# A change to a kernel

A Trainium2 kernel in raw Bass. Each change is traced through the code before it is run; then its result is given, and at the end why.

## The inputs

From the reference program:

~~~python
D_MODEL = 1024
BATCH = 1
SEQ = 512
DEPTH = 1
CHUNK = 64
N_MEM = 256
EPS = 1e-6
ROPE_THETA = 10000.0
NEG = -1e30
A_HEADS = 4
A_DK = 64
A_DV = 2 * A_DK
A_QK_W = A_HEADS * 2 * A_DK
A_WIDTH = A_HEADS * A_DV
Q_BLOCK = 128
B_HEADS = 8
B_DH = 64
B_WIDTH = B_HEADS * B_DH
B_LEFT_CHUNKS = 8
B_MAX_REL = 256
X_HEADS = 4
X_DH = D_MODEL // X_HEADS
D_FF = -(-(8 * D_MODEL) // (3 * 256)) * 256
OFF_QA = 0
OFF_KA = OFF_QA + A_QK_W
OFF_VA = OFF_KA + A_QK_W
OFF_QB = OFF_VA + A_WIDTH
OFF_KB = OFF_QB + B_WIDTH
OFF_VB = OFF_KB + B_WIDTH
OFF_GA = OFF_VB + B_WIDTH
OFF_GB = OFF_GA + D_MODEL
IN_COLS = OFF_GB + D_MODEL
GRID_W = 64
CTX_LEN = 256
D_HYENA = 512
D_GLA = D_MODEL - D_HYENA
GLA_HEADS = 4
GLA_DK = D_GLA // 2
GLA_DV = D_GLA
GLA_HEAD_DK = GLA_DK // GLA_HEADS
GLA_HEAD_DV = GLA_DV // GLA_HEADS
GATE_RANK = 16
GATE_NORMALIZER = 16.0
GLA_CHUNK = 64
SHORT_CONV = 3
FILTER_EMB = 33
FILTER_BANDS = (FILTER_EMB - 1) // 2
FILTER_HIDDEN = 64
FAST_DECAY_PCT = 0.3
def setup_inputs(seed=0):
    out = dict(first_inputs(seed))
    for name, value in second_inputs(seed + 1).items():
        if name != "x":
            out[name + "_2"] = value
    return out
def setup_inputs(seed=0):
    import zlib
    import numpy as np
    out = dict(_drawn_inputs(seed))
    spreads = {}
    factors = {'lam_k1': 3.595,
     'lam_q2': 3.807,
     'rel_bias': 8.0,
     'norm_cross_g': 8.0,
     'norm_mem_g': 6.595,
     'ctx_2': 3.68,
     'c_ctx_2': 4.791,
     'conv_b_2': 3.777,
     'gk_b_fwd_2': 8.0,
     'gk_w_bwd_2': 3.787,
     'gk_b_bwd_2': 8.0,
     'gla_norm_2': 8.0,
     'norm_ffn_g': 5.65,
     'norm_mlp_2': 3.799}
    for name, (base, spread) in spreads.items():
        noise = np.random.default_rng([zlib.crc32(name.encode()), seed]).standard_normal(out[name].shape)
        drawn = base * np.exp(spread * noise) if base else spread * noise
        out[name] = __import__('jax').numpy.asarray(drawn.astype(out[name].dtype))
    for name, factor in factors.items():
        out[name] = (out[name] * factor).astype(out[name].dtype)
    return out
~~~

## The kernel

This version passes the check below. Parts that the changes do not touch are left out, as marked.

~~~python
import collections
from contextlib import ExitStack
import concourse.bass as bass
import numpy as np
from concourse import mybir
ALU = mybir.AluOpType
ACT = mybir.ActivationFunctionType
AX = mybir.AxisListType
F32 = mybir.dt.float32
F32R = mybir.dt.float32r
P = 128
D = 1024
DT = D // P
S = 512
# ... lines 15 to 21 left out
B_HEADS, B_DH = 8, 64
X_HEADS = 4
D_FF = 2816
FT = D_FF // P
# ... lines 26 to 32 left out
RANK = 16
# ... lines 34 to 41 left out
HYP_FIRST = (4, 8, 5, 9, 6, 10, 7, 11, 0, 1)
HYP_LAST = (2, 3)
WEAVE = ([("hyp", i) for i in HYP_FIRST] + [("uu", 0), ("uu", 4), ("hyp", 2), ("uu", 1), ("uu", 5), ("hyp", 3)]
# ... lines 45 to 50 stand in the diff
            ("subln_g", 1), ("gla_norm_2", 1), ("hyena_bias_2", 4), ("gk_b_fwd_2", 2),
            ("gk_b_bwd_2", 2), ("c_2", 8), ("c_ctx_2", 8), ("b_ada_2", 48), ("conv_w_2", 36),
            ("conv_b_2", 12)]
VEC_AT, _at = {}, 0
for _name, _n in VEC_ROWS:
    VEC_AT[_name] = _at
# ... lines 57 to 59 left out
class Stage:
    def __init__(self, name, n, kt, source, ring=(0, 1, 2)):
        self.name, self.n, self.kt, self.source, self.ring = name, n, kt, source, ring
class Unit:
    def __init__(self, stage, i, u):
        self.stage, self.i, self.u = stage, i, u
        self.slot, self.turn = u % SLOTS, u // SLOTS
        self.out = self.bank = self.free = None
class Own:
    def __init__(self, eng, sem):
        self.eng, self.sem, self.n = eng, sem, 0
    def mark(self, ins):
        ins.then_inc(self.sem, 1)
        self.n += 1
    def settle(self):
        self.eng.wait_ge(self.sem, self.n)
    def step(self, ins):
        self.mark(ins)
        self.settle()
def build(nc, t, out):
    ctx = ExitStack()
    with ctx:
        top = [16896]
        def place(name, shape, dt=F32, at=None):
            size = int(np.prod(shape[1:])) * 4
            if at is None:
                at = top[0]
                top[0] += (size + 31) // 32 * 32
            assert at + size <= 229344, (name, at + size)
            return nc.alloc_sbuf_tensor_at(name, shape, dt, offset=at)
        def sem(name):
            return ctx.enter_context(nc.semaphore(name))
        raw = [place(f"raw{i}", [P, SLAB_KT, P]) for i in range(SLOTS)]
        WH = [place(f"WH{i}", [P, SLAB_KT, P], F32R) for i in range(SLOTS)]
        WL = [place(f"WL{i}", [P, SLAB_KT, P], F32R) for i in range(SLOTS)]
# ... lines 95 to 100 left out
        r = place("r", [P, S])
        acc = place("acc", [P, S])
        tmp = [place(f"tmp{i}", [P, S]) for i in range(4)]
        ident = place("ident", [P, P])
        ones = place("ones", [P, P])
        swap = place("swap", [P, P])
# ... lines 107 to 113 stand in the diff
        tiny = place("tiny", [P, 16])
        warm = place("warm", [P, 1])
        tok_r = place("tok_r", [P, 12])
        head_r4 = place("head_r4", [P, G_HEADS, ST])
        nrm = place("nrm", [P, HT])
        gate_w = place("gate_w", [2 * RANK, 2, 256])
        Z = (top[0] + 511) // 512 * 512
        def z(name, kb, shape, dt=F32):
            return place(name, shape, dt, at=Z + int(kb * 1024))
        def hz(name, kb, shape, dt=F32):
            return place(name, shape, dt, at=h_at + int(kb * 1024))
# ... lines 125 to 130 left out
        gates = z("gates", 48, [P, 2 * DT, S])
        tok = z("tok", 48, [P, ST, D])
        rope = z("rope", 64, [P, 2, S])
# ... lines 134 to 141 stand in the diff
        pA = [z(f"pA{i}", 64 + 4 * i, [P, 2, S]) for i in range(4)]
        attB = [z(f"attB{i}", kb, [P, ST, S]) for i, kb in enumerate((8, 32))]
        pB = [z(f"pB{i}", 96 + 2 * i, [P, S]) for i in range(4)]
# ... lines 145 to 160 left out
        oH = z("oH", 0, [P, DT, S], F32R)
        oL = z("oL", 16, [P, DT, S], F32R)
# ... lines 163 to 226 left out
        yH = hz("yH", 0, [P, DT, S], F32R)
        yL = hz("yL", 16, [P, DT, S], F32R)
        mH = [z(f"mH{i}", 32 * i, [P, DT, S], F32R) for i in range(2)]
        mL = [z(f"mL{i}", 32 * i + 16, [P, DT, S], F32R) for i in range(2)]
        final = z("final", 64, [P, ST, D])
# ... lines 232 to 238 stand in the diff
            v = w.rearrange("(k p) n -> p k n", p=P)[:, k0:k0 + kt, :]
            return lambda i: v[:, :, (i + c0) * P:(i + c0 + 1) * P]
# ... lines 241 to 243 left out
        w_ada = t["w_ada_2"][0].rearrange("(k p) n -> p k n", p=P)
        w_ckv = t["w_ckv"][0]
        gu = t["w_gate_up"][0].rearrange("(k p) n -> p k n", p=P)
# ... lines 247 to 251 left out
        stages = [
# ... lines 253 to 255 left out
            Stage("qkb", 8, DT, columns(w_in, c0=12), (0, 1)),
            Stage("gate", 16, DT, columns(w_in, c0=24), (0, 1)),
            Stage("up", 16, 4, pairs(up_a, up_b)),
            Stage("out", 8, DT, columns(t["w_out"][0])),
            Stage("mk", 8, DT, columns(w_ckv)),
            Stage("mv", 8, DT, columns(w_ckv, c0=8)),
# ... lines 262 to 268 stand in the diff
            Stage("sa", 5, 4, columns(t["k_dft"], kt=4)),
            Stage("sb", 4, 4, columns(t["k_dft"], kt=4, c0=4)),
            Stage("qp", 2, DT, columns(w_in2, c0=12)),
            Stage("ogp", 4, DT, columns(w_in2, c0=20)),
            Stage("grp", 1, DT, lambda i: gates_slab),
            Stage("kp", 2, DT, columns(w_in2, c0=14)),
# ... lines 275 to 279 left out
        ] + [Stage(f"m1_{q}", 8, DT, columns(w_m1, c0=8 * q)) for q in (0, 1)] + [
            Stage("m2_0", 8, DT, columns(w_m2, 0)),
            Stage("m1_2", 8, DT, columns(w_m1, c0=16)),
            Stage("m2_1", 8, DT, columns(w_m2, 8)),
            Stage("m1_3", 8, DT, columns(w_m1, c0=24)),
            Stage("m2_2", 8, DT, columns(w_m2, 16)),
            Stage("m2_3", 8, DT, columns(w_m2, 24)),
        ]
# ... lines 288 to 315 stand in the diff
            return at[name, 0].out
        width = lambda s_: 2 * RANK if s_.name == "grp" else P
        slab_in = [sem(f"slab_in{i}") for i in range(SLOTS)]
        high_done = sem("high_done")
        low_done = sem("low_done")
        unit_done = sem("unit_done")
        bank_free = sem("bank_free")
        res = {n: sem("res_" + n) for n in
               ("up", "out", "co", "gu", "dn2", "wo", "m1", "m2_3")}
        tok_in, const_in, vec_in, tables_in, rel_in = (
            sem(n) for n in ("tok_in", "const_in", "vec_in", "tables_in", "rel_in"))
        vec_t, vec_ok, x_t, x_sq, x_c, x_acc, stat_sum, stat_v, stat_r = (
            sem(n) for n in ("vec_t", "vec_ok", "x_t", "x_sq", "x_c", "x_acc", "stat_sum",
                             "stat_v", "stat_r"))
        row_kept = sem("row_kept")
        silu_c, rel_ok, rel_out, rel_back, rel_mm, bias_ok = (
# ... lines 332 to 343 stand in the diff
            sem(n) for n in ("y_ok", "silu_done", "mem_in", "own_v", "own_a", "mod_ok"))
        ctx_in, gla_in, filt_in = (sem(n) for n in ("ctx_in", "gla_in", "filt_in"))
        og_h, yc_ok, yc_h = (sem(n) for n in ("og_h", "yc_ok", "yc_h"))
        h_ok, y_high, head_n = sem("h_ok"), sem("y_high"), sem("head_n")
        mix_high, mem_high, sum_ok, mg_high, o_high, prod_ok, f_high, m_high = (
            sem(n) for n in ("mix_high", "mem_high", "sum_ok", "mg_high", "o_high", "prod_ok", "f_high", "m_high"))
        res_high = {n: sem("high_" + n) for n in ("out", "co")}
        res_sq = {n: sem("square_" + n) for n in ("out", "co", "dn2", "wo", "m2_3")}
        md_t, md_h, md_ok = (sem(n) for n in ("md_t", "md_h", "md_ok"))
        g_mm, g_y, g_ln, g_cum, g_ex, g_arg, g_qk, g_done = (
            sem("gla_" + n) for n in ("mm", "y", "ln", "cum", "ex", "arg", "qk", "done"))
        kend_mm, kend_kept, state_mm, state_ok, fb_mm, att_ok, o_mm, o_sq = (
            sem(n) for n in ("kend_mm", "kend_kept", "state_mm", "state_ok", "fb_mm", "att_ok", "o_mm", "o_sq"))
        gh_v, gh_r, gh_scaled, gh_turned, gh_y = (sem("gla_head_" + n) for n in ("v", "r", "scaled", "turned", "y"))
        f_mm, f_arg, f_sin, f_out = (sem("filt_" + n) for n in ("mm", "arg", "sin", "out"))
        ab_done, ab_sq, ab_h, ab_l, nsum_ok, nrm_mm, nrm_v, nrm_r = (
            sem(n) for n in ("ab_done", "ab_sq", "ab_h", "ab_l", "nsum_ok", "nrm_mm", "nrm_v", "nrm_r"))
        x_ok, x_moved, conv_t, tok_rr, rr_mm = (sem(n) for n in ("x_ok", "x_moved", "conv_t", "tok_rr", "rr_mm"))
        w_ok, wt_mm, wt_h, wt_l, y_t, y_h, y_l, yt_mm, y2_ok = (
            sem(n) for n in ("w_ok", "wt_mm", "wt_h", "wt_l", "y_t", "y_h", "y_l", "yt_mm", "y2_ok"))
        fin_h, fin_t, fin_c, fin_out = (sem(n) for n in ("fin_h", "fin_t", "fin_c", "fin_out"))
# ... lines 365 to 372 stand in the diff
        A_ITEMS, B_ITEMS, C_ITEMS = A_HEADS * ST, B_HEADS * ST, X_HEADS * ST
        AB = A_ITEMS + B_ITEMS
        HEAD_STEPS = (22, 26, 30, 34)
        STEPS = AB + 4
        def item(g):
# ... lines 378 to 383 stand in the diff
            k = with_half.index(g)
            return fill_units[k // 2], k % 2
        def cross_half(s_):
            return (at["cq", 3 + s_ // 2], s_ % 2) if s_ < 10 else (None, 0)
        FILL = [(at[name, i], p) for name, i in WEAVE for p in ((0, 1) if name == "hyp" else (None,))]
# ... lines 389 to 391 left out
        def ended_at(s_):
            un, part = FILL[s_ - 1] if 0 < s_ <= len(FILL) else (None, 0)
# ... lines 394 to 397 left out
        def _(sp):
            sp.dma_start(ident[:], t["k_square"][0]).then_inc(tok_in, 16)
            sp.dma_start(tok[:], t["x"][0].rearrange("(t p) d -> p t d", p=P)).then_inc(tok_in, 16)
            for k, dst in enumerate((swap, anti)):
                sp.dma_start(dst[:], t["k_square"][1 + k]).then_inc(const_in, 16)
            sp.dma_start(rel_ext[:, 0:REL], t["rel_bias"][0]).then_inc(rel_in, 16)
            for name, n in VEC_ROWS:
                c = VEC_AT[name]
# ... lines 406 to 408 left out
                    src = src.rearrange("a b -> (a b)") if len(src.shape) == 2 else src.rearrange("a b c -> (a b c)")
                sp.dma_start(vecload[c:c + n, side, :], src.rearrange("(n p) -> n p", p=P)).then_inc(vec_in, 16)
# ... lines 411 to 423 stand in the diff
                sp.dma_start(gate_w[d * RANK:(d + 1) * RANK, d, :], t[name][0]).then_inc(gla_in, 16)
            load(first_u("gate"), at["up", 3].u)
            sp.wait_ge(unit_done, first_u("up"))
            sp.dma_start(memtok[:], t["mem"][0].rearrange("(t p) d -> p t d", p=P)).then_inc(mem_in, 16)
            load(at["up", 3].u, at["cq", 3].u)
            sp.wait_ge(bank_free, first_out("cq"))
            sp.dma_start(ctxtok[:], t["ctx_2"][0].rearrange("(t p) d -> p t d", p=P)).then_inc(ctx_in, 16)
            load(at["cq", 3].u, first_u("kp"))
            sp.wait_ge(md_ok, 2 * DT)
            sp.dma_start(masks[:], t["k_square"][3:5].rearrange("k p c -> p k c")).then_inc(gla_in, 16)
            sp.dma_start(reset[:], t["k_reset"]).then_inc(gla_in, 16)
            load(first_u("kp"), len(U_))
            for tt in (2, 0, 3, 1):
                if tt < 2:
                    sp.wait_ge(fin_dve, tt + 1)
                else:
                    sp.wait_ge(fin_act, tt - 1)
                sp.dma_start(out[0][tt * P:(tt + 1) * P, :], final[:, tt, :]).then_inc(fin_out, 16)
            sp.wait_ge(fin_out, 64)
        @block.gpsimd
        def _(pool):
# ... lines 445 to 450 left out
            for un in U_:
                s_, n = un.stage, width(un.stage)
                pool.wait_ge(high_done, un.u + 1)
                pool.tensor_tensor(WL[un.slot][:, 0:s_.kt, 0:n], raw[un.slot][:, 0:s_.kt, 0:n],
                                   WH[un.slot][:, 0:s_.kt, 0:n].bitcast(F32),
                                   ALU.subtract).then_inc(low_done, 1)
        @block.scalar
        def _(act):
            own = Own(act, own_a)
            act.wait_ge(const_in, CONSTS_IN)
            def high(u):
                if u >= len(U_):
                    return
                un = U_[u]
                act.wait_ge(slab_in[un.slot], un.turn * 16 + 16)
                if u >= SLOTS:
                    act.wait_ge(unit_done, u - SLOTS + 1)
                s_, n = un.stage, width(un.stage)
                act.activation(WH[un.slot][:, 0:s_.kt, 0:n], raw[un.slot][:, 0:s_.kt, 0:n],
                               ACT.Copy).then_inc(high_done, 1)
# ... lines 471 to 532 left out
            def exp_ab(g):
                kind, n = item(g)
# ... lines 535 to 547 left out
            def keep_ab(m):
                kind, n = item(m)
# ... lines 550 to 555 left out
                dst = (attA if kind == "a" else attB)[h % 2]
# ... lines 557 to 559 left out
            for g in range(STEPS):
                if g < AB:
                    exp_ab(g)
                un, part = half_at(g)
# ... lines 564 to 604 left out
            def exp_c(n):
                act.wait_ge(maxed["c"], n + 1)
                if n >= 4:
                    act.wait_ge(turned["c"], n - 3)
                k = 2 * (n % 4)
                act.activation(pC[n % 4][:], bank(3 + n % 3, MEM), ACT.Exp, bias=tiny[:, k:k + 1], scale=1.0 / 16,
                               accum_out=tiny[:, 8 + k:9 + k]).then_inc(exped["c"], 1)
            def keep_c(m):
                h, qt = m // ST, m % ST
                act.wait_ge(turned["c"], m + 1)
                if h >= 2:
                    act.wait_ge(pv_done["c"], h - 1)
                act.activation(pcT[h % 2][:, :, qt * P:(qt + 1) * P],
                               bank(7, MEM).rearrange("p (t c) -> p t c", c=P), ACT.Copy).then_inc(kept["c"], 1)
            def high_c(h):
                act.wait_ge(pv_done["c"], h + 1)
# ... lines 621 to 625 left out
            for s_ in range(C_ITEMS + 2):
                if s_ < C_ITEMS:
                    exp_c(s_)
                un, part = cross_half(s_)
# ... lines 630 to 635 left out
            high_c(X_HEADS - 1)
            def context(un):
                squared(un, g="norm_ffn_g")
                prep_tile(MEM, 16, un.i, ctxT[:, un.i, :], ctx_sq)
# ... lines 640 to 654 stand in the diff
                if i % 2 == 0:
                    act.wait_ge(bank_free, un.out + 1)
                    act.activation(tmp[i // 2 % 3][:], tmp[i // 2 % 3][:], ACT.Silu).then_inc(silu_done, 1)
# ... lines 658 to 665 stand in the diff
                    act.dma_start(zT[:], t["k_z"]).then_inc(filt_in, 16)
                    act.dma_start(fw[0:EMB, 0, :], t["filt_w1_2"][0]).then_inc(filt_in, 16)
                    act.dma_start(fw[:, 1, :], t["filt_w2_2"][0]).then_inc(filt_in, 16)
                    act.dma_start(fw[:, 2, :], t["filt_w3_2"][0]).then_inc(filt_in, 16)
                    for k, name in enumerate(("filt_b1_2", "filt_b2_2", "filt_b3_2", "filt_freq_2")):
                        act.dma_start(fvec[:, k:k + 1], t[name].rearrange("a p -> p a")).then_inc(filt_in, 16)
# ... lines 672 to 687 stand in the diff
                    act.wait_ge(ab_done, tt + 1)
                    for j in range(2):
                        ins = act.activation(abH[:, j, tt, :], ab[j][:], ACT.Copy)
# ... lines 691 to 702 left out
            def keep_spec(un, dst, m=P):
                high(un.u + SLOTS)
                act.activation(dst, bank(un.bank, S, m), ACT.Copy).then_inc(bank_free, 1)
# ... lines 706 to 756 left out
            def conv_middle(un):
# ... lines 758 to 763 left out
                dst = x0c[:, tile, :] if tile < 4 else wk[:, tile - 4, :] if tile < 8 else tmp[2 + tile % 2][:]
# ... lines 765 to 855 left out
        def _(pe):
# ... lines 857 to 878 left out
            def unit(un, rh, rl, n=S, m=P, extra=None):
# ... lines 880 to 882 left out
                for dst, rh_, rl_, n_ in [(bank(un.bank, n, m), rh, rl, n)] + ([extra(un)] if extra else []):
                    k, kt = 0, un.stage.kt
# ... lines 885 to 913 left out
            def opening(name, rh, rl, order, ready, group):
                first = [at[name, j] for j in range(group)]
# ... lines 916 to 980 left out
            def score_ab(g):
                kind, n = item(g)
# ... lines 983 to 985 left out
                if kind == "a":
                    if n >= 2:
                        pe.wait_ge(exped["ab"], g - 1)
                    for c in range(2):
                        rows = slice(64 * c, 64 * c + 64)
                        ins = pe.matmul(ps[:, 3 + 2 * (n % 2) + c, 0:nk], qA[rows, h, q], kA[rows, h, 0:nk],
                                        start=True, stop=True)
                else:
# ... lines 994 to 997 left out
                    rows = slice(64 * (h % 2), 64 * (h % 2) + 64)
# ... lines 999 to 1001 left out
            def turn_ab(m):
                kind, n = item(m)
# ... lines 1004 to 1010 left out
            def weigh_ab(head):
                pe.wait_ge(kept["ab"], ST * (head + 1))
                if head < A_HEADS:
# ... lines 1014 to 1016 left out
                    v, c, rows, src = vA, slice(h * P, (h + 1) * P), slice(0, P), attA[h % 2]
                else:
# ... lines 1019 to 1023 left out
                    v, c, rows, src = vB, slice(h * B_DH, (h + 1) * B_DH), slice(64 * (h % 2), 64 * (h % 2) + 64), attB[h % 2]
# ... lines 1025 to 1031 left out
            for g in range(STEPS):
# ... lines 1033 to 1046 left out
                un, part = half_at(g)
# ... lines 1048 to 1073 left out
            def score_c(n):
                h, q = n // ST, slice(n % ST * P, (n % ST + 1) * P)
                if n >= 3:
                    pe.wait_ge(exped["c"], n - 2)
# ... lines 1078 to 1082 left out
                ins.then_inc(scored["c"], 1)
            def turn_c(m):
                pe.wait_ge(normed["c"], m + 1)
                if m:
                    pe.wait_ge(kept["c"], m)
                for b in range(2):
                    ins = pe.transpose(ps[:, 7, b * P:(b + 1) * P], pC[m % 4][:, b * P:(b + 1) * P], ident[:])
                ins.then_inc(turned["c"], 1)
# ... lines 1091 to 1097 stand in the diff
                        ins = pe.matmul(bank(b_), vc[:, b, c], pcT[h % 2][:, b, :], start=(b == 0), stop=(b == 1))
                ins.then_inc(pv_done["c"], 1)
            for i in range(3):
# ... lines 1101 to 1104 left out
            for s_ in range(C_ITEMS + 4):
                if s_ < C_ITEMS:
                    score_c(s_)
                un, part = cross_half(s_)
                if un:
# ... lines 1110 to 1122 stand in the diff
                m = s_ - 2
                if m >= ST and m % ST == 1:
# ... lines 1125 to 1133 stand in the diff
                if i < 2:
                    piece(un, oH, oL, (6, 7), 6, DT)
                else:
                    unit(un, oH, oL)
# ... lines 1138 to 1154 stand in the diff
                    pe.matmul(bank(6, S, HID), fw[0:EMB, 0, :], zT[:], start=True, stop=True).then_inc(f_mm, 1)
                else:
                    pe.wait_ge(f_sin, i)
                    pe.matmul(bank(6, S, HID), fw[:, i, :], fh[(i - 1) % 2][:], start=True, stop=True).then_inc(f_mm, 1)
            def filter_out(tt):
                pe.wait_ge(f_sin, 3)
                if tt >= 2:
                    pe.wait_ge(ab_done, tt - 1)
                for j in range(2):
# ... lines 1164 to 1182 stand in the diff
            for i in range(8):
# ... lines 1184 to 1192 stand in the diff
                unit(at["dn2", i], fH[:, 15:22], fL[:, 15:22])
                if i == 1:
# ... lines 1195 to 1217 left out
            def gate_mm(g):
                if g:
                    pe.wait_ge(g_y, g)
                else:
                    pe.wait_ge(bank_free, at["grp", 0].out + 1)
# ... lines 1223 to 1259 left out
            def states(k):
# ... lines 1261 to 1264 left out
                for half_ in range(2):
                    h = 2 * (g % 2) + half_
                    rows = slice(64 * half_, 64 * half_ + 64)
# ... lines 1268 to 1278 left out
            def scores_gla(h):
                rows = slice(64 * (h % 2), 64 * (h % 2) + 64)
# ... lines 1281 to 1291 left out
            def weigh_gla(h):
                rows = slice(64 * (h % 2), 64 * (h % 2) + 64)
# ... lines 1294 to 1375 left out
            for tt in range(ST):
                ins = pe.matmul(ps[:, 7, tt:tt + 1], acc[:, tt * P:(tt + 1) * P], ones[:, 0:1], start=True, stop=True,
                                skip_group_check=True)
            ins.then_inc(stat_sum, 1)
        @block.vector
        def _(dve):
# ... lines 1382 to 1393 left out
            def rest(src, dh, dl):
                return dve.tensor_tensor(dl, src, dh.bitcast(F32), ALU.subtract)
# ... lines 1396 to 1419 left out
            for c in range(2):
                own.step(dve.tensor_tensor(lam_parts[:, 2 * c, :], lam_parts[:, 2 * c, :], lam_parts[:, 2 * c + 1, :], ALU.mult))
                dve.reduce_sum(lam_s[:, c:c + 1], lam_parts[:, 2 * c, :], AX.X).then_inc(lam_ok, 1)
            dve.wait_ge(lam_exp, 1)
# ... lines 1424 to 1428 left out
            for i in range(9):
                if i < 8:
                    un = at["rope", i]
                    dve.wait_ge(unit_done, un.u + 1)
# ... lines 1433 to 1441 left out
            def times_r(dst, rr=r, n=S):
                def one(un):
                    dve.wait_ge(unit_done, un.u + 1)
                    dve.tensor_tensor(dst(un.i), bank(un.bank, n), rr[:, 0:n], ALU.mult).then_inc(bank_free, 1)
                return one
            def values(name, c0, rr=r, n=S):
                for i in range(st[name].n):
                    un = at[name, i]
                    dve.wait_ge(unit_done, un.u + 1)
                    if i >= 2:
# ... lines 1452 to 1460 stand in the diff
            gate_tile = times_r(lambda i: gates[:, i, :])
            def evict_ab(g):
                un, part = half_at(g)
                if part:
                    if un.stage.name == "qkb":
                        qk_tile(un)
                        return
                    if un.i == 0:
                        dve.wait_ge(pv_done["ab"], 3)
                    if un.i == 4:
                        dve.wait_ge(pv_done["ab"], 4)
                    gate_tile(un)
            def max_ab(g):
                kind, n = item(g)
                h, qt = n // ST, n % ST
                nk, k = (qt + 1) * P, 2 * (n % 4)
                dve.wait_ge(scored["ab"], g + 1)
                if kind == "a":
# ... lines 1479 to 1481 left out
                    dve.tensor_scalar(tiny[:, k:k + 2], tiny[:, k:k + 2], -(A_DK ** -0.5), None, ALU.mult).then_inc(maxed["ab"], 1)
                else:
                    if n >= 4:
                        dve.wait_ge(turned["ab"], g - 3)
# ... lines 1486 to 1489 left out
                    dve.tensor_scalar(tiny[:, k:k + 1], tiny[:, k:k + 1], -1.0, None, ALU.mult).then_inc(maxed["ab"], 1)
            def norm_ab(g):
                kind, n = item(g)
                nk, k = (n % ST + 1) * P, 2 * (n % 4)
                dve.wait_ge(exped["ab"], g + 1)
# ... lines 1495 to 1611 left out
            def max_c(n):
                k = 2 * (n % 4)
                dve.wait_ge(scored["c"], n + 1)
                own.step(dve.tensor_reduce(tiny[:, k:k + 1], bank(3 + n % 3, MEM), AX.X, ALU.max))
                dve.tensor_scalar(tiny[:, k:k + 1], tiny[:, k:k + 1], -1.0 / 16, None, ALU.mult).then_inc(maxed["c"], 1)
            def norm_c(n):
                k, p = 2 * (n % 4), pC[n % 4][:]
                dve.wait_ge(exped["c"], n + 1)
                own.step(dve.reciprocal(tiny[:, 8 + k:9 + k], tiny[:, 8 + k:9 + k]))
                dve.tensor_scalar(p, p, tiny[:, 8 + k:9 + k], None, ALU.mult).then_inc(normed["c"], 1)
            def out_c(h):
                dve.wait_ge(pv_done["c"], h + 1)
# ... lines 1624 to 1631 stand in the diff
                    max_c(s_)
                un, part = cross_half(s_ - 1) if s_ else (None, 0)
                if part:
# ... lines 1635 to 1646 left out
            for p in range(FT):
                gate_un, up_un = at["gu", 2 * p], at["gu", 2 * p + 1]
                dve.wait_ge(unit_done, gate_un.u + 1)
                dve.tensor_tensor(tmp[p % 3][:], bank(gate_un.bank), r[:], ALU.mult).then_inc(bank_free, 1)
                dve.wait_ge(unit_done, up_un.u + 1)
# ... lines 1652 to 1656 left out
                rest(tmp[3][:], fH[:, p, :], fL[:, p, :]).then_inc(res["gu"], 1)
                dve.wait_ge(res["gu"], p + 1)
# ... lines 1659 to 1671 left out
            def filter_rows(un_i):
                tt = un_i // 2
                if un_i % 2 == 0:
# ... lines 1675 to 1682 left out
                    dve.tensor_tensor(ab[1][:], hb[0][:], hb[1][:], ALU.subtract).then_inc(ab_done, 1)
# ... lines 1684 to 1694 left out
            residual("dn0", squares=False, after=filter_layer)
            own.step(dve.memset(nsum[:], 0.0))
# ... lines 1697 to 1707 stand in the diff
                own.mark(dve.scalar_tensor_tensor(gain[:, c, :], mod[:, m:m + DT, col], 1.0,
                                                  vec[:, VEC_AT[name]:VEC_AT[name] + DT], ALU.add, ALU.mult))
            own.settle()
            c = VEC_AT["norm_final_g"]
            own.step(dve.tensor_tensor(gain[:, 3, :], gain[:, 0, :], vec[:, c:c + DT], ALU.mult))
# ... lines 1713 to 1727 left out
            def modulate(n0, src, rr, n, which, shift, dh, dl):
                for k in range(DT + 1):
# ... lines 1730 to 1734 left out
                    if k >= 1:
                        q = k - 1
                        dve.wait_ge(md_h, n0 + k)
                        dve.scalar_tensor_tensor(dl[:, q, :], tmp[q % 3][:, 0:n], shift(q), dh[:, q, :].bitcast(F32),
                                                 ALU.add, ALU.subtract).then_inc(md_ok, 1)
                dve.wait_ge(md_ok, n0 + DT)
            modulate(0, x, bank(6), S, 3, lambda k: mod[:, k, 0:1], hH, hL)
            def copy_unit(name, i, dst, scale=1.0, also=None, m=P):
                un = at[name, i]
                dve.wait_ge(unit_done, un.u + 1)
# ... lines 1745 to 1826 left out
            def conv(un):
                tile, b3 = un.i, bank(un.bank).rearrange("p (r c) -> p r c", c=CHUNK)
                dst = x0c[:, tile, :] if tile < 4 else wk[:, tile - 4, :] if tile < 8 else tmp[2 + tile % 2][:]
# ... lines 1830 to 2026 left out
def kernel(**inputs):
# ... lines 2028 to 2039 left out
    outs = []
    for i, (shape, dtype) in enumerate(_OUTS):
        dt = _mybir.dt.from_np(_np.dtype(dtype))
        outs.append(nc.dram_tensor(f"out_{i}_dram", shape, dt, kind="ExternalOutput").ap())
# ... lines 2044 to 2047 left out
~~~

## The check

Each version is built for the chip and then run in the instruction-level simulator with its race detector on. The run must end, and the outputs must be finite and agree with the reference within bounds. A version can fail by a data race, a semaphore race, a deadlock, NaN or inf, wrong values, a read of memory that it has not written, or a refusal by the build. The simulator fills memory that was never written with NaN and refuses most reads of bytes that still belong to an earlier tile. The race detector takes semaphore waits and drains, with what follows from them, as order. Queue order serves between TensorE's matmuls and transposes, except in the row-tile case below; on another engine it does not order a compute instruction's write after an earlier compute instruction's read, whatever the distance. It also counts as data races, when nothing orders them, two engines on one PSUM bank and 32-partition quadrant, reads included; two matmuls from different row tiles of one tiling mode into one bank and quadrant; and two Pool instructions in which different Q7 cores both read or both write the same 16 partitions, the cores being counted from each operand's start partition. A wait on an engine's compute instruction covers its earlier compute instructions. Most reads of SBUF or PSUM bytes last written under another tensor's name are refused, padding included.

## Change 1, to the kernel above

~~~diff
--- before.py
+++ after.py
@@ -45,6 +45,7 @@
          + [("uu", i) for i in (2, 6, 3, 7)])
 STATE_ORDER = (0, 2, 1, 3)
 SLOTS = 3
+ADA_PARTS = 12
 SLAB_KT = 8
 VEC_ROWS = [("norm_mix_g", 8), ("norm_cross_g", 8), ("norm_mem_g", 8), ("norm_ffn_g", 8),
             ("norm_final_g", 8), ("norm_mix_2", 8), ("norm_mlp_2", 8), ("norm_final_2", 8),
@@ -107,7 +108,6 @@
         anti = place("anti", [P, P])
         vec = place("vec", [P, VECS])
         cS = place("cS", [P, DT, 2])
-        cR = place("cR", [P, DT, 4], F32R)
         mod = place("mod", [P, 48, 2])
         gain = place("gain", [P, 4, DT])
         lam_s = place("lam_s", [P, 8])
@@ -134,8 +134,9 @@
         vecload = z("vecload", 68, [P, 2, P])
         lam_parts = z("lam_parts", 70, [P, 4, A_DK])
         bias_t = z("bias_t", 80, [P, B_HEADS, S])
-        rows = [z(f"rows{i}", kb, [4, S]) for i, kb in enumerate((93, 89))]
-        mod_rows = hz("mod_rows", 0, [48, 4, P])
+        rows = [z(f"rows{i}", kb, [P, 256]) for i, kb in enumerate((93, 89))]
+        mod_rows = hz("mod_rows", 0, [24, 8, P])
+        ada_w = [z(f"ada_w{i}", kb, [P, DT, S]) for i, kb in enumerate((28, 72))]
         hankel = z("hankel", 0, [P, B_HEADS, S])
         rel_ext = z("rel_ext", 16, [B_HEADS, 768])
         attA = [z(f"attA{i}", 48 + 8 * i, [P, ST, S]) for i in range(2)]
@@ -232,7 +233,7 @@
         ps = ctx.enter_context(nc.psum_tensor("ps", [P, 8, S], F32))
         def bank(i, n=S, m=P):
             return ps[0:m, i, 0:n]
-        mod_dram = nc.dram_tensor("mod_rows_dram", (4, 6 * D), F32, kind="Internal")
+        mod_dram = nc.dram_tensor("mod_rows_dram", (P, 3 * D), F32, kind="Internal")
         x_dram = nc.dram_tensor("x_kept_dram", (P, DT, S), F32, kind="Internal")
         bias_dram = nc.dram_tensor("bias_ext", (B_HEADS, 768), F32, kind="Internal")
         def columns(w, k0=0, kt=DT, c0=0):
@@ -262,7 +263,6 @@
             Stage("cq", 8, DT, columns(t["w_cq"][0]), (0, 1)),
             Stage("co", 8, DT, columns(t["w_co"][0])),
             Stage("gu", 44, DT, pairs(gu[:, :, 0:D_FF], gu[:, :, D_FF:2 * D_FF])),
-            Stage("ada", 48, DT, lambda i: w_ada[:, 2 * (i % 4):2 * (i % 4) + 2, i // 4 * S:(i // 4 + 1) * S]),
             Stage("dn0", 8, 8, columns(t["w_down"][0], 0, 8)),
             Stage("dn1", 8, 7, columns(t["w_down"][0], 8, 7)),
             Stage("dn2", 8, 7, columns(t["w_down"][0], 15, 7)),
@@ -288,28 +288,21 @@
         st = {s_.name: s_ for s_ in stages}
         order = []
         for s_ in stages:
-            if s_.name in ("gu", "dn0"):
-                first = 0 if s_.name == "gu" else st["gu"].n
-                for i in range(s_.n):
-                    order.append((s_, i))
-                    if first + i < st["ada"].n:
-                        order.append((st["ada"], first + i))
-            elif s_.name == "hyp":
+            if s_.name == "hyp":
                 order += [(st[name], i) for name, i in WEAVE]
             elif s_.name == "ogp":
                 order += [(s_, 0), (s_, 1), (st["grp"], 0), (s_, 2), (s_, 3)]
-            elif s_.name not in ("ada", "uu", "grp"):
+            elif s_.name not in ("uu", "grp"):
                 order += [(s_, i) for i in range(s_.n)]
         U_ = [Unit(s_, i, u) for u, (s_, i) in enumerate(order)]
         at = {(un.stage.name, un.i): un for un in U_}
         outs, in_bank, made = 0, {}, collections.Counter()
         for un in U_:
-            if un.stage.name != "ada":
-                un.out, un.bank = outs, un.stage.ring[made[un.stage.name] % len(un.stage.ring)]
-                made[un.stage.name] += 1
-                un.free = in_bank.get(un.bank, 0)
-                outs += 1
-                in_bank[un.bank] = outs
+            un.out, un.bank = outs, un.stage.ring[made[un.stage.name] % len(un.stage.ring)]
+            made[un.stage.name] += 1
+            un.free = in_bank.get(un.bank, 0)
+            outs += 1
+            in_bank[un.bank] = outs
         def first_u(name):
             return at[name, 0].u
         def first_out(name):
@@ -332,12 +325,14 @@
             sem(n) for n in ("silu_c", "rel_ok", "rel_out", "rel_back", "rel_mm", "bias_ok"))
         rot_done, roped, v_turned, v_kept, sig_done = (
             sem(n) for n in ("rot_done", "roped", "v_turned", "v_kept", "sig_done"))
-        cond_ok, mod_in, mod_mm, lam_exp, lam_ok = (
-            sem(n) for n in ("cond_ok", "mod_in", "mod_mm", "lam_exp", "lam_ok"))
+        ada_done, mod_in, mod_mm, lam_exp, lam_ok = (
+            sem(n) for n in ("ada_done", "mod_in", "mod_mm", "lam_exp", "lam_ok"))
+        ada_in = sem("ada_in")
         row_out = [sem(f"row_out{i}") for i in range(2)]
-        scored, maxed, exped, normed, turned, kept, pv_done, pv_out = (
+        scored, maxed, exped, normed, turned, kept, pv_done = (
             {k: sem(f"{n}_{k}") for k in ("ab", "c")} for n in
-            ("scored", "maxed", "exped", "normed", "turned", "kept", "pv_done", "pv_out"))
+            ("scored", "maxed", "exped", "normed", "turned", "kept", "pv_done"))
+        pv_out = sem("pv_out")
         out_a, out_b = sem("out_a"), sem("out_b")
         head_sq, head_mm, head_v, head_r = (sem(n) for n in ("head_sq", "head_mm", "head_v", "head_r"))
         y_ok, silu_done, mem_in, own_v, own_a, mod_ok = (
@@ -365,8 +360,6 @@
         fin_dve, fin_act = sem("fin_scaled_dve"), sem("fin_scaled_act")
         STATS = ["x", "mem", "cross", "ctx", "ffn", "fin1", "mix2", "mlp2", "fin2"]
         stat_no = {n: i for i, n in enumerate(STATS)}
-        def wide(a):
-            return a[:].rearrange("p (a b) c -> p a (b c)", a=2)
         def vcol(name, i=0):
             c = VEC_AT[name]
             return vec[:, c + i:c + i + 1]
@@ -378,6 +371,8 @@
             return ("a", g) if g < A_ITEMS else ("b", g - A_ITEMS)
         fill_units = [at["qkb", i] for i in range(8)] + [at["gate", i] for i in range(16)]
         with_half = [g for g in range(STEPS) if g not in HEAD_STEPS]
+        def ada_after(i):
+            return i % 2 == 1 and 0 <= (i - 3) // 2 < ADA_PARTS
         def half_at(g):
             if g not in with_half:
                 return None, 0
@@ -411,13 +406,24 @@
             sp.dma_start(rope[:], t["k_rope"].rearrange("a p s -> p a s")).then_inc(tables_in, 16)
             for k, name in enumerate(("lam_q1", "lam_k1", "lam_q2", "lam_k2")):
                 sp.dma_start(lam_parts[:, k, :], t[name][0].partition_broadcast(P)).then_inc(tables_in, 16)
+            def load_ada(b, part):
+                if part == 0:
+                    if b < 2:
+                        sp.wait_ge(unit_done, first_u("gu"))
+                    else:
+                        sp.wait_ge(ada_done, b - 1)
+                    if b:
+                        sp.wait_ge(ada_in, 64 * b)
+                for k in (4 * part, 4 * part + 2):
+                    sp.dma_start(ada_w[b % 2][:, k:k + 2, :], w_ada[:, k:k + 2, b * S:(b + 1) * S]).then_inc(ada_in, 16)
             def load(lo, hi):
                 for un in U_[lo:hi]:
                     if un.u >= SLOTS:
                         sp.wait_ge(low_done, un.u - (SLOTS - 1))
                     s_ = un.stage
-                    dst = wide(raw[un.slot]) if s_.name == "ada" else raw[un.slot][:, 0:s_.kt, 0:width(s_)]
-                    sp.dma_start(dst, s_.source(un.i)).then_inc(slab_in[un.slot], 16)
+                    sp.dma_start(raw[un.slot][:, 0:s_.kt, 0:width(s_)], s_.source(un.i)).then_inc(slab_in[un.slot], 16)
+                    if s_.name == "gu" and 0 <= un.i - SLOTS < 2 * ADA_PARTS:
+                        load_ada((un.i - SLOTS) // 2, (un.i - SLOTS) % 2)
             load(0, first_u("gate"))
             sp.wait_ge(const_in, CONSTS_IN)
             for d, name in enumerate(("gk_w_fwd_2", "gk_w_bwd_2")):
@@ -640,15 +646,13 @@
             follow("co", context)
             stat("ctx", rc, MEM)
             stat("ffn", r)
-            def keep_rows(i):
-                if i % 4 == 3:
-                    b = i // 4
-                    if b >= 2:
-                        act.wait_ge(row_out[b % 2], 16 * (b // 2))
-                    act.wait_ge(unit_done, at["ada", i].u + 1)
-                    act.activation(rows[b % 2][:], bank(5, S, 4), ACT.Copy).then_inc(row_kept, 1)
-                    act.wait_ge(row_kept, b + 1)
-                    act.dma_start(mod_dram[:, b * S:(b + 1) * S], rows[b % 2][:]).then_inc(row_out[b % 2], 16)
+            def keep_rows(b):
+                if b >= 2:
+                    act.wait_ge(row_out[b % 2], 16 * (b // 2))
+                act.wait_ge(ada_done, b + 1)
+                act.activation(rows[b % 2][:], bank(5, 256), ACT.Copy).then_inc(row_kept, 1)
+                act.wait_ge(row_kept, b + 1)
+                act.dma_start(mod_dram[:, b * 256:(b + 1) * 256], rows[b % 2][:]).then_inc(row_out[b % 2], 16)
             for i in range(2 * FT):
                 un = at["gu", i]
                 high(un.u + SLOTS)
@@ -658,8 +662,8 @@
                 else:
                     act.wait_ge(prod_ok, i // 2 + 1)
                     act.activation(fH[:, i // 2, :], tmp[3][:], ACT.Copy).then_inc(f_high, 1)
-                high(at["ada", i].u + SLOTS)
-                keep_rows(i)
+                if ada_after(i - 1):
+                    keep_rows((i - 4) // 2)
             for i in range(8):
                 high(at["dn0", i].u + SLOTS)
                 if i == 0:
@@ -672,16 +676,17 @@
                     act.dma_start(fout[:], t["filt_wout_2"][0]).then_inc(filt_in, 16)
                 if i == 3:
                     act.dma_start(decay[:], t["k_decay"].rearrange("(t p) c -> p t c", p=P)).then_inc(filt_in, 16)
-                if i < 4:
-                    high(at["ada", 2 * FT + i].u + SLOTS)
-                    keep_rows(2 * FT + i)
                 if i in (2, 4, 6):
                     act.wait_ge(f_arg, i // 2)
                     act.activation(fh[(i // 2 - 1) % 2][:], ft[0][:], ACT.Sin).then_inc(f_sin, 1)
                 if i == 4:
                     for k in range(2):
                         act.wait_ge(row_out[k], 16 * 6)
-                    act.dma_start(mod_rows[:], mod_dram[:, :].rearrange("c (m p) -> m c p", p=P)).then_inc(mod_in, 16)
+                    for q in range(2):
+                        for e in range(2):
+                            first = 32 * (2 * q + e)
+                            act.dma_start(mod_rows[:, 4 * e + 2 * q:4 * e + 2 * q + 2, :],
+                                          mod_dram[first:first + 2, :].rearrange("c (m p) -> m c p", p=P)).then_inc(mod_in, 16)
             def high_ab(un):
                 if un.i % 2:
                     tt = un.i // 2
@@ -1091,7 +1096,7 @@
             def weigh_c(h):
                 pe.wait_ge(kept["c"], ST * (h + 1))
                 if h:
-                    pe.wait_ge(pv_out["c"], 2 * h)
+                    pe.wait_ge(pv_out, 2 * h)
                 for j, b_ in enumerate((2, 6)):
                     c = slice((2 * h + j) * P, (2 * h + j + 1) * P)
                     for b in range(2):
@@ -1110,13 +1115,13 @@
                     half(un, part, hH, hL)
                 if s_ == 10:
                     begin(co0)
-                    pe.wait_ge(pv_out["c"], 2)
+                    pe.wait_ge(pv_out, 2)
                     piece(co0, oH, oL, (0, 1), 0, DT)
                 if s_ == 11:
                     begin(co1)
                     piece(co1, oH, oL, (0, 1), 0, DT)
                 if s_ in (14, 16):
-                    pe.wait_ge(pv_out["c"], 4)
+                    pe.wait_ge(pv_out, 4)
                     piece(co0 if s_ == 14 else co1, oH, oL, (2, 3), 2, DT)
                 if 0 <= s_ - 2 < C_ITEMS:
                     turn_c(s_ - 2)
@@ -1125,9 +1130,9 @@
                     weigh_c(m // ST - 1)
                 if s_ == 18:
                     for un in (co0, co1):
-                        pe.wait_ge(pv_out["c"], 6)
+                        pe.wait_ge(pv_out, 6)
                         piece(un, oH, oL, (4, 5), 4, DT)
-            pe.wait_ge(pv_out["c"], 2 * X_HEADS)
+            pe.wait_ge(pv_out, 2 * X_HEADS)
             pe.wait_ge(ctx_in, 16)
             for i in range(DT):
                 un = at["co", i]
@@ -1138,17 +1143,17 @@
                 prep_tile(ctxtok, 2, 16, i)
             pe.wait_ge(x_acc, 3 * DT)
             pe.matmul(bank(6, MEM), ones[:], ctx_acc[:], start=True, stop=True).then_inc(stat_sum, 1)
-            def ada(i):
-                un = at["ada", i]
-                pe.wait_ge(low_done, un.u + 1)
-                if i % 4 == 0 and i:
-                    pe.wait_ge(row_kept, i // 4)
-                for q in range(2):
-                    for w in (WH, WL):
-                        k = 2 * (i % 4) + q
-                        ins = pe.matmul(bank(5, S, 4), cR[:, k, :], wide(w[un.slot])[:, q, :],
-                                        start=(k == 0 and w is WH), stop=(k == DT - 1 and w is WL))
-                ins.then_inc(unit_done, 1)
+            def ada(b):
+                pe.wait_ge(ada_in, 64 * (b + 1))
+                if b:
+                    pe.wait_ge(row_kept, b)
+                for k in range(0, DT, 2):
+                    for q in range(2):
+                        for e in range(2):
+                            j = 32 * (2 * q + e)
+                            ins = pe.matmul(ps[j:j + 2, 5, 0:256], cS[:, k + q, :], ada_w[b % 2][:, k + q, e * 256:(e + 1) * 256],
+                                            start=(k == 0), stop=(k == DT - 2), skip_group_check=True)
+                ins.then_inc(ada_done, 1)
             def filter_mm(i):
                 if i == 0:
                     pe.wait_ge(filt_in, 16 * 9)
@@ -1164,19 +1169,18 @@
                     ins = pe.matmul(bank((3, 6)[tt % 2] + j), fh[0][:, tt * P:(tt + 1) * P],
                                     fout[:, j * D_HY:(j + 1) * D_HY], start=True, stop=True)
                 ins.then_inc(f_out, 1)
-            pe.wait_ge(cond_ok, 1)
+            pe.wait_ge(silu_c, 2)
             for i in range(2 * FT):
                 if i == 0:
                     opening("gu", hH, hL, tiles(), res["co"], 1)
                     stat("ffn", res["co"], DT)
                 else:
                     unit(at["gu", i], hH, hL)
-                ada(i)
+                if ada_after(i):
+                    ada((i - 3) // 2)
             pe.wait_ge(res["gu"], 15)
             for i in range(8):
                 unit(at["dn0", i], fH[:, 0:8], fL[:, 0:8])
-                if i < 4:
-                    ada(2 * FT + i)
                 if i in (1, 3, 5):
                     filter_mm(i // 2)
             filter_out(0)
@@ -1184,9 +1188,12 @@
                 unit(at["dn1", i], fH[:, 8:15], fL[:, 8:15])
                 if i in (1, 3, 5):
                     filter_out(i // 2 + 1)
-            pe.wait_ge(mod_in, 16)
-            for c in range(4):
-                ins = pe.transpose(ps[:, 5, c * 48:(c + 1) * 48], mod_rows[:, c, :], ident[0:48, 0:48])
+            pe.wait_ge(mod_in, 64)
+            for c in range(2):
+                for e in range(2):
+                    for q in range(2):
+                        ins = pe.matmul(ps[:, 5, c * 48 + e * 24:c * 48 + e * 24 + 24], mod_rows[:, 4 * e + 2 * q + c, :], ident[0:24, 0:24],
+                                        start=(q == 0), stop=(q == 1), skip_group_check=True)
             ins.then_inc(mod_mm, 1)
             pe.wait_ge(res["gu"], FT)
             for i in range(8):
@@ -1452,9 +1459,6 @@
                         dve.wait_ge(v_turned, c0 + i - 1)
                     dve.tensor_tensor(tmp[i % 2][:, 0:n], bank(un.bank, n), rr[:, 0:n], ALU.mult).then_inc(bank_free, 1)
                 dve.wait_ge(v_turned, c0 + st[name].n)
-            dve.wait_ge(silu_c, 2)
-            own.step(dve.tensor_scalar(cR[:, :, 0:2], cS[:], 1.0, None, ALU.mult))
-            dve.tensor_tensor(cR[:, :, 2:4], cS[:], cR[:, :, 0:2].bitcast(F32), ALU.subtract).then_inc(cond_ok, 1)
             values("va", 0)
             values("vb", 4)
             qk_tile = times_r(lambda i: (qB if i < 4 else kB)[:, i % 4, :])
@@ -1624,8 +1628,8 @@
                 dve.wait_ge(o_high, h + 1)
                 for j, b_ in enumerate((2, 6)):
                     c = 2 * h + j
-                    rest(bank(b_), oH[:, c, :], oL[:, c, :]).then_inc(pv_out["c"], 1)
-                dve.wait_ge(pv_out["c"], 2 * h + 2)
+                    rest(bank(b_), oH[:, c, :], oL[:, c, :]).then_inc(pv_out, 1)
+                dve.wait_ge(pv_out, 2 * h + 2)
             each("cq", query_tile, 0, 3)
             for s_ in range(C_ITEMS + 1):
                 if s_ < C_ITEMS:
@@ -1697,11 +1701,10 @@
             residual("dn1", squares=False, after=filter_rows)
             dve.wait_ge(mod_mm, 1)
             for c in range(2):
-                own.step(dve.tensor_tensor(mod[:, :, c], ps[:, 5, c * 48:(c + 1) * 48],
-                                           vec[:, VEC_AT["b_ada_2"]:VEC_AT["b_ada_2"] + 48], ALU.add))
-                ins = dve.tensor_tensor(mod[:, :, c], ps[:, 5, (2 + c) * 48:(3 + c) * 48], mod[:, :, c], ALU.add)
-                if c == 0:
-                    own.step(ins)
+                ins = dve.tensor_tensor(mod[:, :, c].rearrange("p (b e m) -> p e b m", e=2, m=2),
+                                        ps[:, 5, c * 48:(c + 1) * 48].rearrange("p (e b m) -> p e b m", e=2, m=2),
+                                        vec[:, VEC_AT["b_ada_2"]:VEC_AT["b_ada_2"] + 48].rearrange("p (b e m) -> p e b m", e=2, m=2),
+                                        ALU.add)
             ins.then_inc(mod_ok, 1)
             dve.wait_ge(mod_ok, 1)
             for c, (name, m, col) in enumerate((("norm_mix_2", 8, 0), ("norm_mix_2", 8, 1), ("norm_mlp_2", 32, 0))):
~~~

### Trace

1. Hunks in order.
   - Adds `ADA_PARTS = 12` and drops `cR`.
   - `rows` goes from [4,512] to [P,256]. `mod_rows` goes from [48,4,P] to [24,8,P]. `ada_w` is new: two [P,8,512] tiles at Z+28 and Z+72 KB.
   - `mod_dram` becomes (128, 3072).
   - Stage "ada" leaves the unit list, so unit and slot numbers are recomputed.
   - `cond_ok` becomes `ada_done`, `ada_in` is new, and `pv_out` becomes one semaphore. `wide` is dropped and `ada_after` added.
   - SP gets `load_ada`. ScalarE gets a new `keep_rows` and four `mod_rows` DMAs.
   - TensorE gets a new `ada(b)` into bank 5 and eight matmuls replacing the transposes.
   - VectorE loses the `cR` build and the `silu_c` wait. The `mod` add becomes one instruction per column.

2. Units. With "ada" gone, `order` holds gu 0..43, then dn0. ScalarE calls `high(un.u + SLOTS)` once per gu and dn0 unit, so each slab gets one high and slots turn by u%3. `unit_done` is no longer raised by `ada`, and no "ada" unit is counted in `un.u`. The counts agree.

3. Loads. The condition `0 <= un.i - SLOTS < 24` takes gu 3..26, with block b at gu 3+2b (part 0) and 4+2b (part 1). Each part issues two DMAs of two k rows, so a block adds 4*16 = 64. The last block reads columns 5632..6143 of 6144. Can block b+1 fill the count TensorE waits for? SP issues `sp.wait_ge(ada_in, 64 * b)` before block b's first DMA, so blocks never share the count in flight. TensorE's `64 * (b + 1)` can be met only by complete blocks.

4. Buffer reuse. Block 2 waits `ada_done` >= 1, so ada(0) has read `ada_w[0]`. Block 11 waits `ada_done` >= 10, which is ada(9), the previous user of slot 1. Closed.

5. Deadlock. `ada(b)` comes after gu unit 2b+3 and needs part 1, issued after the slab of gu 2b+4.
   - That slab waits for low of gu 2b+1, whose high is issued in ScalarE trip 2b-2 and needs its own slab loaded and gu 2b-2 done.
   - `ada(b)` also waits `row_kept` >= b, from `keep_rows(b-1)` in trip 2b+2. That trip first needs the slab of gu 2b+5, which SP issues after `load_ada(b,0)` (waits `ada_done` b-1) and `load_ada(b,1)`. It also needs gu 2b+2 done and the gate product of 2b+2.
   - All of these precede `ada(b)` in TensorE's order. First trip: ada(0) at i=3, keep_rows(0) at i=4. Last: ada(11) at i=25, keep_rows(11) at i=26. No cycle.

6. Accumulation. For j = 32*(2q+e), quadrant 0 takes k=0,2,4,6 for e=0 and quadrant 1 the same k for e=1; quadrants 2 and 3 take k=1,3,5,7. Do interleaved groups clear one another? The Trainium skill's PSUM page limits `first_mm`'s clearing to the bank on the quadrants written. Each output is 2 partitions in its own quadrant, with start only at k=0. All use K=128, so row tiles do not differ. Output starts 0/32/64/96 are legal column tiles. Both operands are fp32: `cS[:, k+q, :]` is [128,2] and the moving slice [128,256]. Legal.

7. The copy reads `bank(5, 256)` on all 128 partitions, though `ada` writes only 8. Are the rest NaN? Item n=2 of the cross attention uses `bank(3 + n % 3, MEM)`, bank 5 with columns 0:256; `max_c` and `exp_c` read it over 128 partitions, so it was written. The name is `ps` in both cases. Stale finite rows reach `mod_dram` and are never picked up. The copy waits `ada_done` b+1 and the next ada waits `row_kept`, so bank 5 has no two engines at once. gu uses banks 0..2.

8. Who else holds Z+28..44 and Z+72..88? Before: SP waits `unit_done` >= first_u("gu"), so every co unit is finished, including its reads of oL's tail at 28..32. `bias_t` and `pA` belong to the earlier attention. The places of `ctxtok`, `ctxT`, `fH` and `fL` are left out. A context transpose trailing co 7 would not be covered by that wait if `ctxtok` lay there; the printed lines do not show this.
   After: if `fH` and `fL` (44 KB each) reach these bytes at tile 14, that tile follows `unit_done` of gu 29. A wait on a TensorE instruction covers earlier ones, including ada(11) after gu 25. The windows equal tiles 14..21 of two 44 KB arrays at 0 and 44, which fits a bound of 12 blocks.

9. `rows` now spans 128 partitions but only 1 KB each, inside the column bytes already used. ScalarE waits `row_out[b%2]` >= 16*(b//2) before rewriting: b=2 waits 16, b=11 waits 80. The final wait of 96 on each semaphore matches six DMAs each. The DMA waits `row_kept` b+1. Closed.

10. `mod_rows` grows from 2 to 4 KB at h_at. Its DMA comes in dn0 trip 4, after gu's reads of `hH`. Whether a filter buffer sits at h_at+2 KB is in left-out lines; nothing printed shows one.

11. Indices. Row 32*(2q+e)+c, column 256b+n of `mod_dram` is half sum q of column 512b+256e+n. The DMA puts rows c=0,1 at `mod_rows[m, 4e+2q+c, p]` with m = 2b+mm. Its source is [24,2,128] and its destination [24,2,128]. All eight slots are written, and `mod_in` reaches 4*16 = 64. The matmul `mod_rows[:, 4e+2q+c, :]` against ident[0:24,0:24] gives [128,24] at c*48+e*24. q=0 starts and q=1 adds immediately after, so a later group's start clears bits only after this sum is complete. Destination tile 4b+2e+mm matches `"p (b e m) -> p e b m"`, and the PSUM side is `(e b m)`. The values are right.

12. The `mod` add has three free dimensions and one PSUM input. The Trainium skill's scalar-operand page calls the layout three 3-D patterns. The SBUF page keeps the partition count separate, so three free dimensions should fit. The two columns write disjoint elements and the second raises `mod_ok`, which covers the first. Removing `own.step` drops only a same-bytes dependence that is gone.

13. Removed waits. TensorE now waits `silu_c` >= 2 itself, the count that VectorE required before reading `cS`. VectorE loses its wait on ScalarE there. The next writes are `tmp[i % 2]`, and any ScalarE reader of them lies in left-out lines. Every printed `pv_out["c"]` use was renamed. Dropping `cR` frees 128 bytes per partition.

14. Weighing. Nothing printed fails. The riskiest new access is `ada_w` in the shared Z area, closed on the late side by `unit_done` of gu 29 covering ada(11) and on the early side by the wait on first_u("gu"). The unseen placements of the context buffers and `mod_rows`' neighbours leave some risk of a race. The forecast is that the version passes.

Verdict before the run: it passes the check (chance of passing: 79 in 100).

### Result

The version passed the check. It also gave the right result on a Trainium2 chip.

## Why change 1 passed

A near version failed with a data race:

~~~text
PsumBankConflict: PSUM bank conflict (core 0): PE WRITE(ps) and the earlier PE WRITE(ps) both use PSUM bank 5, partitions 0-31, and nothing orders them: the earlier instruction is PE instruction #4208 and engine PE is only synchronized with PE instructions through #4141. PSUM collision: two Tensor Engine matmuls from different row tiles (stationary operands at SBUF partitions 0 and 32, tiling mode 32x128) write the same PSUM bank quadrant (partitions 0-127 and 0-127) without ordering. The PE array runs different row tiles of one tiling mode concurrently; on trn2 this is NRT error 1004 (PSUM_COLLISION) at 4 or more fp32 columns per matmul and silently wrong sums at 1-2 columns.
[cut]
~~~

From that version to this one:

~~~diff
--- before.py
+++ after.py
@@ -136,5 +136,5 @@
         bias_t = z("bias_t", 80, [P, B_HEADS, S])
         rows = [z(f"rows{i}", kb, [P, 256]) for i, kb in enumerate((93, 89))]
-        mod_rows = hz("mod_rows", 0, [64, 4, P])
+        mod_rows = hz("mod_rows", 0, [24, 8, P])
         ada_w = [z(f"ada_w{i}", kb, [P, DT, S]) for i, kb in enumerate((28, 72))]
         hankel = z("hankel", 0, [P, B_HEADS, S])
@@ -686,5 +686,5 @@
                         for e in range(2):
                             first = 32 * (2 * q + e)
-                            act.dma_start(mod_rows[32 * e:32 * e + 24, 2 * q:2 * q + 2, :],
+                            act.dma_start(mod_rows[:, 4 * e + 2 * q:4 * e + 2 * q + 2, :],
                                           mod_dram[first:first + 2, :].rearrange("c (m p) -> m c p", p=P)).then_inc(mod_in, 16)
             def high_ab(un):
@@ -1192,7 +1192,6 @@
             for c in range(2):
                 for e in range(2):
-                    some = slice(32 * e, 32 * e + 24)
                     for q in range(2):
-                        ins = pe.matmul(ps[:, 5, c * 48 + e * 24:c * 48 + e * 24 + 24], mod_rows[some, 2 * q + c, :], ident[some, some],
+                        ins = pe.matmul(ps[:, 5, c * 48 + e * 24:c * 48 + e * 24 + 24], mod_rows[:, 4 * e + 2 * q + c, :], ident[0:24, 0:24],
                                         start=(q == 0), stop=(q == 1), skip_group_check=True)
             ins.then_inc(mod_mm, 1)
~~~

The place most easily broken is the eight-matmul group into bank 5 after `pe.wait_ge(mod_in, 64)`. Each stationary operand is `mod_rows[:, 4 * e + 2 * q + c, :]` on 24 partitions from partition 0, and the moving one is `ident[0:24, 0:24]`. All eight therefore use one row tile, and TensorE queue order serves between them and for q=1 adding to q=0.

The near version kept the e=1 rows at partitions 32 to 55 (`some = slice(32 * e, 32 * e + 24)`). Its message names stationary operands at partitions 0 and 32, tiling mode 32x128, and bank 5. The message does not give the lines, but the diff to the passing version changes only `mod_rows`, its DMA and these matmuls, so the pair is an e=0 and an e=1 matmul. Their columns are disjoint, but the clash is by bank and quadrant, and no wait stands between them.

The rule is in the check's text, the message and the Trainium skill's PSUM page, and they agree. At 24 fp32 columns each the message gives error 1004 on trn2; the near version on a chip is not run. Placing e in the free dimension, `[24, 8, P]`, removes the second row tile.

The four-quadrant groups in `ada` contract over all 128 partitions, so they have no differing row tiles. Their `start` at k=0 clears only the written quadrant.

The trace in hindsight. The forecast was right. Steps 6 and 11 carried it: quadrant-wise clearing for `ada`, and the index map with q=0 and q=1 adjacent. Step 6 tested row tiles for `ada`; step 11 did not test them for the 24-row matmuls, where the near version failed, and step 14 ranked `ada_w` riskiest instead. Steps 8, 10 and 13 rested on left-out lines: the places of `ctxtok`, `fH` and `fL`, the neighbours of `mod_rows`, and ScalarE readers of `tmp`. The pass settles those doubts for the simulator's race detector, as well as the three-free-dimension add in step 12. The right result on the chip is a separate observation.

To carry over. When TensorE matmuls contract over 32 or fewer partitions and share a PSUM bank and quadrant, compare the start partitions of their stationary operands: different row tiles of one tiling mode need a wait or an explicit drain between them even when the output columns are disjoint.
